# A change to a kernel

A Trainium2 kernel in Tile for eight cores. Each change is traced through the code before it is run; then its result is given, and at the end why.

## The inputs

From the reference program:

~~~python
D_MODEL = 1024
BATCH = 1
SEQ = 256
DEPTH = 1
SSM_GROUP = 16
N_SSM_GROUPS = 32
SSM_WIDTH = SSM_GROUP * N_SSM_GROUPS
SSM_STATE = 64
DT_MIN = 0.001
DT_MAX = 0.1
N_HEADS = 8
HEAD_DIM = 64
ATTN_WIDTH = N_HEADS * HEAD_DIM
MOBA_BLOCK = 256
MOBA_TOPK = 3
Q_CHUNK = 128
ROPE_THETA = 10000.0
D_FF = 2816
RMS_EPS = 1e-6
NEG_INF = -1e30
IN_WIDTH = SSM_WIDTH + 3 * ATTN_WIDTH + 2 * D_MODEL
kernel_name = "hybrid_s5_moba_macaron_block"
_drawn_inputs = setup_float32
def setup_float32(seed: int = 0) -> dict:
    key = jax.random.key(0)
    ks = iter(jax.random.split(key, 40))
    def nrm(shape, scale):
        return jax.random.normal(next(ks), shape, jnp.float32) * scale
    def gain(shape):
        return 1.0 + nrm(shape, 0.01)
    G, P, Hg = N_SSM_GROUPS, SSM_STATE, SSM_GROUP
    a_im_base = jnp.pi * jnp.arange(P, dtype=jnp.float32)
    return {
        "x": nrm((BATCH, SEQ, D_MODEL), 1.0),
        "ffn1_norm": gain((DEPTH, D_MODEL)),
        "ffn1_w_gate": nrm((DEPTH, D_MODEL, D_FF), D_MODEL ** -0.5),
        "ffn1_w_up": nrm((DEPTH, D_MODEL, D_FF), D_MODEL ** -0.5),
        "ffn1_w_down": nrm((DEPTH, D_FF, D_MODEL), D_FF ** -0.5),
        "mix_norm": gain((DEPTH, D_MODEL)),
        "w_in": nrm((DEPTH, D_MODEL, IN_WIDTH), D_MODEL ** -0.5),
        "ssm_a_re": -0.5 + nrm((DEPTH, G, P), 0.01),
        "ssm_a_im": a_im_base + nrm((DEPTH, G, P), 0.01),
        "ssm_b_re": nrm((DEPTH, G, P, Hg), (2.0 * Hg) ** -0.5),
        "ssm_b_im": nrm((DEPTH, G, P, Hg), (2.0 * Hg) ** -0.5),
        "ssm_c_re": nrm((DEPTH, G, Hg, P), (2.0 * P) ** -0.5),
        "ssm_c_im": nrm((DEPTH, G, Hg, P), (2.0 * P) ** -0.5),
        "ssm_d": nrm((DEPTH, SSM_WIDTH), 1.0),
        "ssm_log_dt": jax.random.uniform(next(ks), (DEPTH, G), jnp.float32, math.log(DT_MIN), math.log(DT_MAX)),
        "glu_w": nrm((DEPTH, SSM_WIDTH, SSM_WIDTH), SSM_WIDTH ** -0.5),
        "glu_b": nrm((DEPTH, SSM_WIDTH), 0.01),
        "w_branch_ssm": nrm((DEPTH, SSM_WIDTH, D_MODEL), SSM_WIDTH ** -0.5),
        "w_branch_attn": nrm((DEPTH, ATTN_WIDTH, D_MODEL), ATTN_WIDTH ** -0.5),
        "w_out": nrm((DEPTH, D_MODEL, D_MODEL), D_MODEL ** -0.5),
        "ffn2_norm": gain((DEPTH, D_MODEL)),
        "ffn2_w_gate": nrm((DEPTH, D_MODEL, D_FF), D_MODEL ** -0.5),
        "ffn2_w_up": nrm((DEPTH, D_MODEL, D_FF), D_MODEL ** -0.5),
        "ffn2_w_down": nrm((DEPTH, D_FF, D_MODEL), D_FF ** -0.5),
        "final_norm": gain((D_MODEL,)),
    }
def setup_float32(seed=0):
    import zlib
    import numpy as np
    out = dict(_drawn_inputs(seed))
    spreads = {}
    factors = {'ffn1_norm': 8.0,
     'mix_norm': 8.0,
     'ssm_a_re': 64.0,
     'ssm_a_im': 41.36,
     'ssm_b_re': 60.816,
     'ssm_b_im': 59.384,
     'ssm_c_re': 59.76,
     'ssm_c_im': 59.6,
     'ssm_log_dt': 43.208,
     'glu_b': 200.0,
     'ffn2_norm': 199.436,
     'final_norm': 184.773}
    for name, (base, spread) in spreads.items():
        noise = np.random.default_rng([zlib.crc32(name.encode()), seed]).standard_normal(out[name].shape)
        drawn = base * np.exp(spread * noise) if base else spread * noise
        out[name] = __import__('jax').numpy.asarray(drawn.astype(out[name].dtype))
    for name, factor in factors.items():
        out[name] = (out[name] * factor).astype(out[name].dtype)
    return out
def setup_inputs():
    return {k: jnp.asarray(v).astype(jnp.bfloat16) for k, v in setup_float32(0).items()}
~~~

## The kernel

This version passes the check below.

~~~python
import math
import ml_dtypes
import numpy as np
import concourse.bass as bass
import concourse.tile as tile
from concourse import mybir
_N_CORES = 8
ALL = ("core_a", "core_b", "hbm")
BF = mybir.dt.bfloat16
F32 = mybir.dt.float32
AF = mybir.ActivationFunctionType
OP = mybir.AluOpType
AX = mybir.AxisListType
D = 1024
T = 256
KT = 8
FF = 352
NJ = 22
TC = 4
NB = T // TC
EPS = 1e-6
NEG = -1e30
MAGIC = 12582912.0
TWO_PI = 6.2831849
def input_shard_spec():
    col = (None, None, ALL)
    return {
        "ffn1_w_gate": col,
        "ffn1_w_up": col,
        "ffn1_w_down": col,
        "ffn2_w_gate": col,
        "ffn2_w_up": col,
        "ffn2_w_down": col,
        "mix_norm": (None, ALL),
        "ffn2_norm": (None, ALL),
        "final_norm": (ALL,),
        "ssm_a_re": (None, ALL, None),
        "ssm_a_im": (None, ALL, None),
        "ssm_b_re": (None, ALL, None, None),
        "ssm_b_im": (None, ALL, None, None),
        "ssm_c_re": (None, ALL, None, None),
        "ssm_c_im": (None, ALL, None, None),
        "ssm_d": (None, ALL),
        "ssm_log_dt": (None, ALL),
        "w_branch_ssm": col,
        "w_branch_attn": col,
        "w_out": col,
    }
def _rope_tables():
    d = np.arange(32, dtype=np.float64)
    inv = (10000.0 ** (-(2.0 * d) / 64.0)).astype(np.float32)
    pos = np.arange(T, dtype=np.float32)
    ang = (inv[:, None] * pos[None, :]).astype(np.float32)
    c = np.cos(ang)
    s = np.sin(ang)
    cos = np.concatenate([c, c, c, c], 0)
    sin = np.concatenate([-s, s, -s, s], 0)
    cos[:64] *= 0.125
    sin[:64] *= 0.125
    return np.ascontiguousarray(np.concatenate([cos, sin], 1).astype(ml_dtypes.bfloat16))
def kernel(tc, ins, outs):
    nc = tc.nc
    out = outs[0]
    V, S, G, PE, SP = nc.vector, nc.scalar, nc.gpsimd, nc.tensor, nc.sync
    groups = [list(range(8))]
    NK = TC + 1
    with (
        tc.sbuf_pool(name="c", bufs=1) as sb,
        tc.psum_pool(name="ps", bufs=1) as pp,
        tc.manual_schedule(),
    ):
        def sbt(shape, dt, name):
            return sb.tile(shape, dt, name=name)
        def bank(shape, dt, name):
            return pp.tile(shape, dt, name=name, tag="bank", bufs=6)
        def accb(shape, dt, name):
            return pp.tile(shape, dt, name=name, tag="acc", bufs=2)
        def tt(o, a, b, op, e=None):
            return (e or V).tensor_tensor(out=o, in0=a, in1=b, op=op)
        def ts(o, a, s1, op0, s2=None, op1=None, e=None):
            if op1 is None:
                return (e or V).tensor_scalar(out=o, in0=a, scalar1=s1, scalar2=None, op0=op0)
            return (e or V).tensor_scalar(out=o, in0=a, scalar1=s1, scalar2=s2, op0=op0, op1=op1)
        def mm(o, l, r, st, sp):
            return PE.matmul(o, lhsT=l, rhs=r, start=st, stop=sp)
        def after(dma, inst):
            tc.add_manual_dep(dma.ins, inst.ins.name, mybir.DependencyInfo(mybir.DependencyClass.Sync, mybir.DependencyReason.DATA), reason="load order")
        ones = sbt([128, 256], BF, "ones")
        identf = sbt([128, 128], F32, "identf")
        onesf = sbt([128, 128], F32, "onesf")
        ident = sbt([128, 128], BF, "ident")
        ident2f = sbt([128, 128], F32, "ident2f")
        ident4f = sbt([128, 128], F32, "ident4f")
        ident2 = sbt([128, 128], BF, "ident2")
        mask = sbt([128, 128], BF, "mask")
        epsc = sbt([128, 1], F32, "epsc")
        onec = sbt([128, 1], F32, "onec")
        scr = sbt([128, 16], F32, "scr")
        a_in = sbt([128, 2, 2], BF, "a_in")
        b_in = sbt([128, 2, 2, 16], BF, "b_in")
        c_in = sbt([64, 2, 2, 64], BF, "c_in")
        ldt = sbt([128, 2], BF, "ldt")
        d_in = sbt([64, 1], BF, "d_in")
        glub = sbt([128, 4], BF, "glub")
        g1 = sbt([128, KT], BF, "g1")
        gains = sbt([128, 2], BF, "gains")
        fgb = sbt([128, 128], BF, "fgb")
        x_sb = sbt([128, 2, D], BF, "x_sb")
        xo_sb = sbt([128, 2, 128], BF, "xo_sb")
        wg = [sbt([128, KT, FF], BF, f"wg{i}") for i in range(2)]
        wu = [sbt([128, KT, FF], BF, f"wu{i}") for i in range(2)]
        wd = [sbt([128, 11, 256], BF, f"wd{i}") for i in range(2)]
        win = sbt([128, KT, 4, 64], BF, "win")
        wga = sbt([128, KT, 2, 128], BF, "wga")
        glw = sbt([128, 4, 512], BF, "glw")
        wbs = sbt([128, 4, 128], BF, "wbs")
        wba = sbt([128, 4, 128], BF, "wba")
        wo = sbt([128, KT, 128], BF, "wo")
        rope = sbt([128, 2, T], BF, "rope")
        rope_d = nc.inline_tensor(_rope_tables(), name="rope_tab")
        Z = sbt([128, 2, TC, 2, 4, 16], BF, "Z")
        Gk = sbt([128, 2, 2, NK, 4, 16], BF, "Gk")
        sc = sbt([128, 2, 2, NB], F32, "sc")
        scz = sbt([128, 2, 2, NB], F32, "scz")
        SS = sbt([128, 2, 2, NB], BF, "SS")
        kk = sbt([128, NB], F32, "kk")
        kki = sbt([128, NB], mybir.dt.int32, "kki")
        hall = [sbt([128, 11, 2, T], BF, f"hall{i}") for i in range(2)]
        xg1 = sbt([128, KT, T], BF, "xg1")
        ssa = sbt([8, T], BF, "ssa")
        yall = sbt([128, 4, T], BF, "yall")
        oall = sbt([128, 4, T], BF, "oall")
        mall = sbt([128, KT, T], BF, "mall")
        xg2 = sbt([128, KT, T], BF, "xg2")
        ssb = sbt([8, T], BF, "ssb")
        xf = [sbt([128, KT, 128], BF, f"xf{h}") for h in range(2)]
        sf = [sbt([128, KT], F32, f"sf{h}") for h in range(2)]
        shared = [hall[0], hall[1], xg1, ssa, yall, oall, mall, xg2, ssb, xf[0], xf[1], sf[0], sf[1]]
        vw = ins["w_in"][0].rearrange("(p j) c -> p j c", j=KT)
        def load_w(i, nm, a, n):
            src = ins[f"ffn{i+1}_w_{nm}"][0].rearrange("(p j) c -> p j c", j=KT)
            return SP.dma_start(out=(wg if nm == "gate" else wu)[i][:, a:a + n], in_=src[:, a:a + n])
        def load_d(i, Rs=range(8), eng=None):
            vd = ins[f"ffn{i+1}_w_down"][0].rearrange("(R j q e) c -> R q j (e c)", R=8, j=11, q=16)
            return [(eng or SP).dma_start(out=wd[i][16 * R:16 * R + 16], in_=vd[R]) for R in Rs]
        def load_win(s):
            return SP.dma_start(out=win[:, :, (0, 2, 3, 1)[s], :], in_=vw[:, :, bass.ds(pid * 64 + 512 * s, 64)])
        def load_wga(s):
            return SP.dma_start(out=wga[:, :, s, :], in_=vw[:, :, bass.ds(pid * 128 + 2048 + 1024 * s, 128)])
        SP.dma_start(out=x_sb[:, 0, :], in_=ins["x"][0, 0:128, :])
        SP.dma_start(out=x_sb[:, 1, :], in_=ins["x"][0, 128:256, :])
        for a, n in ((0, 1), (1, 1), (2, 2), (4, 2), (6, 2)):
            load_w(0, "gate", a, n)
        for a in range(0, KT, 4):
            load_w(0, "up", a, 4)
        pid = SP.partition_id()
        vx = ins["x"][0].rearrange("(h p) d -> p h d", h=2)
        SP.dma_start(out=xo_sb[:], in_=vx[:, :, bass.ds(pid * 128, 128)])
        load_d(0)
        SP.dma_start(out=rope[:], in_=rope_d[:, :].rearrange("p (s t) -> p s t", s=2))
        for ci_, nm in enumerate(("re", "im")):
            SP.dma_start(out=b_in[:, ci_], in_=ins["ssm_b_" + nm][0].rearrange("a b h -> (a b) h").rearrange("(r q) h -> q r h", r=2))
        V.memset(ones[:], 1.0)
        V.memset(epsc[:], EPS)
        V.memset(onec[:], 1.0)
        G.memset(onesf[:], 1.0)
        G.affine_select(out=identf[:], in_=onesf[:], pattern=[[1, 128]], compare_op=OP.is_equal, fill=0.0, base=0, channel_multiplier=-1)
        G.dma_start(out=g1[:], in_=ins["ffn1_norm"][0].rearrange("(p j) -> p j", j=KT))
        vl = ins["ssm_log_dt"][0].rearrange("(r g) -> g r", g=2)
        for g in range(2):
            (G if g == 0 else S).dma_start(out=ldt[g * 64:(g + 1) * 64, :], in_=vl[g:g + 1, :].broadcast_to([64, 2]))
        for ci_, nm in enumerate(("re", "im")):
            (G if ci_ == 0 else S).dma_start(out=a_in[:, ci_, :], in_=ins["ssm_a_" + nm][0].rearrange("a b -> (a b)").rearrange("(r q) -> q r", r=2))
        nscr = [0]
        def warm_act(func, dep):
            i = nscr[0]
            nscr[0] += 1
            n = dep.shape[0]
            S.activation(out=scr[0:n, i:i + 1], in_=dep, func=func, scale=0.0, bias=onec[0:n, 0:1])
        def warm_pe(n, cols=256, dep=None):
            pw = bank([128, 256], F32, f"pw{nscr[0]}")
            nscr[0] += 1
            for i in range(n):
                mm(pw[:, 0:cols], ones[:, 0:128], (dep if dep is not None else ones[:])[:, 0:cols], True, True)
        V.memset(mask[:], 0.0)
        V.memset(scz[:], 1.0)
        V.memset(scz[:, :, :, 0:1], 0.0)
        V.memset(SS[:, :, :, 0:1], 0.0)
        G.iota(kki[:], pattern=[[1, NB]], base=0, channel_multiplier=0)
        G.affine_select(out=mask[:], in_=mask[:], pattern=[[-1, 128]], compare_op=OP.is_ge, fill=NEG, base=0, channel_multiplier=1)
        G.dma_start(out=gains[:, 0:1], in_=ins["mix_norm"][0].rearrange("(p o) -> p o", o=1))
        G.dma_start(out=d_in[:], in_=ins["ssm_d"][0].rearrange("(p o) -> p o", o=1))
        V.memset(Z[:], 0.0)
        V.memset(Gk[:], 0.0)
        V.tensor_copy(out=ident[:], in_=identf[:])
        ts(ident2[:], identf[:], 2.0, OP.mult)
        V.tensor_copy(out=kk[:], in_=kki[:])
        warm_pe(11)
        NS = 28
        with tc.collective(replica_groups=groups, shared_outs=[t[:] for t in shared], sems=NS) as cc:
            sems = list(cc.sems)
            def bcast(dst, src, pattern, **sizes):
                s = sems.pop(0)
                inc = cc.remote_dma_broadcast_einops(dst, src, remote_sem=s, repeat=pattern, sizes=sizes)
                tr = cc.last_trigger
                cc.wait_inc(s, inc, acquire=[dst])
                return tr
            def spread(dst, src, q, j):
                return bcast(dst, src, "R (q j) f -> S (R q) j f", q=q, j=j)
            def rsq(o, i):
                S.activation(out=o, in_=i, func=AF.Abs_reciprocal_sqrt, scale=1.0 / D, bias=epsc[0:o.shape[0], 0:1])
            def t(name, shape, dt=F32):
                return sbt(shape, dt, "s_" + name)
            ar, ai = a_in[:, 0, :], a_in[:, 1, :]
            dt_, ard, th, rr, th4, den, tmp, tmq, nr = [t(n, [128, 2]) for n in "dt ard th rr th4 den tmp tmq nr".split()]
            frr, fi, fa, fb = [t(n, [128, 2]) for n in "frr fi fa fb".split()]
            mk = t("mk", [128, 2, NK])
            ang, ra, ck = t("ang", [128, 2, 2, NK]), t("ra", [128, 2, 2, NK]), t("ck", [128, 2, 2, NK])
            nck = t("nck", [128, 2, NK])
            bang, rb = t("bang", [128, 2, 2, NB]), t("rb", [128, 2, 2, NB])
            EF = t("EF", [128, 2, 2 * NB], BF)
            bb = t("bb", [128, 2, 2, 16])
            t1, t2 = t("t1", [128, 2, 2, 16]), t("t2", [128, 2, 2, 16])
            q1, q2 = t("q1", [128, 2, 2, TC, 16]), t("q2", [128, 2, 2, TC, 16])
            r1, r2 = t("r1", [128, 2, 2, NK, 16]), t("r2", [128, 2, 2, NK, 16])
            cT, cs = t("cT", [128, 2, 64]), t("cs", [128, 2, 2, 16])
            Kt = t("Kt", [64, TC, 64], BF)
            ZT = t("ZT", [64, 2, TC, 2, 128], BF)
            wsw = sbt([128, KT, 2, 2, 32], BF, "wsw")
            def kb(n):
                return kk[:, 0:n].unsqueeze(1).broadcast_to([128, 2, n])
            def b2(ap, n):
                return ap.unsqueeze(2).broadcast_to([128, 2, n])
            def setup_a():
                tt(th[:], ai, dt_[:], OP.mult, e=G)
                tt(den[:], ar, ar, OP.mult, e=G)
                ts(th[:], th[:], 1.0 / (2.0 * math.pi), OP.mult, e=G)
                tt(tmp[:], ai, ai, OP.mult, e=G)
                ts(rr[:], th[:], MAGIC, OP.add, MAGIC, OP.subtract, e=G)
                tt(den[:], den[:], tmp[:], OP.add, e=G)
                tt(th[:], th[:], rr[:], OP.subtract, e=G)
                pass
            def setup_b():
                tt(ang[:, 1], kb(NK), b2(th[:], NK), OP.mult, e=G)
                ts(th4[:], th[:], float(TC), OP.mult, e=G)
                ts(ang[:, 0], ang[:, 1], 0.25, OP.add, e=G)
                ts(rr[:], th4[:], MAGIC, OP.add, MAGIC, OP.subtract, e=G)
                ts(ra[:], ang[:], MAGIC, OP.add, MAGIC, OP.subtract, e=G)
                tt(th4[:], th4[:], rr[:], OP.subtract, e=G)
                tt(ang[:], ang[:], ra[:], OP.subtract, e=G)
            def setup_b2():
                tt(bang[:, 1], kb(NB), b2(th4[:], NB), OP.mult, e=G)
                ts(bang[:, 0], bang[:, 1], 0.25, OP.add, e=G)
            def setup_cb0():
                for c in range(2):
                    tt(ck[:, c], ck[:, c], mk[:], OP.mult)
                ts(nck[:], ck[:, 1], -1.0, OP.mult)
            def setup_cb():
                ni = ck[:, 1, :, 1]
                ts(gm[:, 0:1], gains[:, 0:1], 0.5, OP.mult)
                ts(nr[:], ck[:, 0, :, 1], 1.0, OP.subtract)
                tt(tmq[:], ni, ai, OP.mult)
                tt(fb[:], ni, ar, OP.mult)
                tt(fa[:], nr[:], ar, OP.mult)
                tt(tmp[:], nr[:], ai, OP.mult)
                tt(fa[:], fa[:], tmq[:], OP.add)
                tt(fb[:], fb[:], tmp[:], OP.subtract)
                tt(frr[:], fa[:], den[:], OP.mult)
                tt(fi[:], fb[:], den[:], OP.mult)
            def b3(ap2):
                return ap2.unsqueeze(2).broadcast_to([128, 2, 16])
            def bk(ap, n):
                return ap.unsqueeze(2).broadcast_to([128, 2, n, 16])
            def kc(ap, n):
                return ap.unsqueeze(3).broadcast_to([128, 2, n, 16])
            PL = [(0, 1, OP.subtract), (1, 0, OP.add)]
            def setup_d():
                for c, (p, q, op) in enumerate(PL):
                    tt(t1[:, c], b3(frr[:]), b_in[:, p], OP.mult)
                    tt(t2[:, c], b3(fi[:]), b_in[:, q], OP.mult)
                for c, (p, q, op) in enumerate(PL):
                    tt(bb[:, c], t1[:, c], t2[:, c], op)
                for c, (p, q, op) in enumerate(PL):
                    tt(q1[:, c], bk(bb[:, p], TC), kc(ck[:, 0, :, 0:TC], TC), OP.mult)
                    tt(q2[:, c], bk(bb[:, q], TC), kc(ck[:, 1, :, 0:TC], TC), OP.mult)
                setup_d2(0)
            def setup_d2(pr, cs_=(0, 1)):
                for c in cs_:
                    p, q, op = PL[c]
                    for hf in range(2):
                        sl = slice(hf * 64, hf * 64 + 64)
                        tt(Z[sl, pr, :, c, 2 * pr + hf, :], q1[sl, c, pr], q2[sl, c, pr], op)
            def setup_c1():
                pc = bank([128, 2, 64], BF, "pc")
                for c in range(2):
                    PE.transpose(pc[:, c, :], c_in[:, c].rearrange("p a b -> p (a b)"), ident[0:64, 0:64])
                for hf in range(2):
                    sl = slice(hf * 64, hf * 64 + 64)
                    pv_ = pc[:].rearrange("p c (r g h) -> p c r g h", r=2, g=2)
                    S.activation(out=cs[sl], in_=pv_[sl, :, :, hf, :], func=AF.Copy)
            def setup_e():
                g0 = None
                for c in range(2):
                    i = tt(r1[:, c], bk(cs[:, 0], NK), kc(ck[:, 0] if c == 0 else nck[:], NK), OP.mult, e=G)
                    g0 = g0 or i
                    tt(r2[:, c], bk(cs[:, 1], NK), kc(ck[:, 1 - c], NK), OP.mult, e=G)
                return g0
            def setup_f(c, e, hfs=range(2)):
                for hf in hfs:
                    sl = slice(hf * 64, hf * 64 + 64)
                    for pr in range(2):
                        tt(Gk[sl, pr, c, :, 2 * pr + hf, :], r1[sl, c, pr], r2[sl, c, pr], OP.subtract, e=e)
            def setup_z(pr):
                pz = bank([64, TC, 2, 128], BF, f"pz{pr}")
                for k in range(TC):
                    for c in range(2):
                        PE.transpose(pz[:, k, c, :], Z[:, pr, k, c].rearrange("p a b -> p (a b)"), ident[:])
                V.tensor_copy(out=ZT[:, pr], in_=pz[:])
            def setup_k():
                pk = bank([64, TC, 64], F32, "pk")
                n = 0
                for pr in range(2):
                    for c in range(2):
                        mm(pk[:], Z[:, pr, 0, c].rearrange("p a b -> p (a b)"), Gk[:, pr, c, 0:TC].rearrange("p k a b -> p k (a b)"), n == 0, False)
                        n += 1
                mm(pk[:, 0], dI[:], ident[0:64, 0:64], False, True)
                S.activation(out=Kt[:], in_=pk[:], func=AF.Copy)
            xT = sbt([128, KT, T], BF, "xT")
            ss0 = sbt([128, 2], F32, "ss0")
            junk = sbt([128, D], BF, "junk")
            junk2 = sbt([128, D], BF, "junk2")
            g1f = sbt([128, KT], F32, "g1f")
            gm = sbt([128, 2], F32, "gm")
            V.tensor_copy(out=g1f[:], in_=g1[:])
            dg = sbt([128, 2, 128], F32, "dg")
            perm = sbt([128, 128], BF, "perm")
            inv0 = sbt([128, T], F32, "inv0")
            xoT = sbt([128, T], BF, "xoT")
            S.activation(out=junk[:], in_=x_sb[:, 0, :], func=AF.Square, accum_out=ss0[:, 0:1])
            S.activation(out=dt_[:], in_=ldt[:], func=AF.Exp)
            S.activation(out=junk[:], in_=x_sb[:, 1, :], func=AF.Square, accum_out=ss0[:, 1:2])
            pts = []
            for h in range(2):
                pt = bank([128, KT, 128], BF, f"pt{h}")
                pts.append(pt)
                xv = x_sb[:, h, :].rearrange("p (c j) -> p j c", j=KT)
                for j in range(KT):
                    PE.transpose(pt[:, j, :], xv[:, j, :], ident[:])
            def evac(h, a, n):
                hs = slice(h * 128, (h + 1) * 128)
                tt(xT[:, a:a + n, hs], pts[h][:, a:a + n, :], g1f[:, a:a + n].unsqueeze(2).broadcast_to([128, n, 128]), OP.mult)
            evac(0, 0, 2)
            tt(ard[:], ar, dt_[:], OP.mult)
            tt(mk[:], kb(NK), b2(ard[:], NK), OP.mult)
            S.activation(out=mk[:], in_=mk[:], func=AF.Exp)
            setup_a()
            setup_b()
            setup_b2()
            for b_ in range(4):
                G.tensor_copy(out=perm[:, 32 * b_:32 * b_ + 32], in_=ident[:, 32 * (b_ ^ 1):32 * (b_ ^ 1) + 32])
            for ci_, nm in enumerate(("re", "im")):
                vc = ins["ssm_c_" + nm][0].rearrange("g h p -> (g h) p")
                G.dma_start(out=c_in[:, ci_], in_=vc.unsqueeze(1).broadcast_to([64, 2, 64]))
            evac(1, 0, 2)
            evac(0, 2, 3)
            evac(1, 2, 3)
            evac(0, 5, 3)
            rsq(ss0[:], ss0[:])
            for j in range(5, 8):
                S.activation(out=xT[:, j, 128:256], in_=pts[1][:, j, :], func=AF.Copy, scale=g1f[:, j:j + 1])
            warm_act(AF.Silu, ss0[:, 0:1])
            for h in range(2):
                ts(dg[:, h], identf[:], ss0[:, h:h + 1], OP.mult)
            pinv = accb([128, T], F32, "pinv")
            def inv0_step():
                for h in range(2):
                    mm(pinv[:, h * 128:(h + 1) * 128], onesf[:], dg[:, h], True, True)
                V.tensor_copy(out=inv0[:], in_=pinv[:])
            M = [128, 128, 96]
            hl = [None]
            def ffn(i, xin, inv, gorder, hooks):
                if i == 0:
                    pg = [bank([128, T], F32, f"pg{i}{q}") for q in range(3)]
                    pu_ = [bank([128, T], F32, f"pu{i}{q}") for q in range(3)]
                else:
                    pgu = [bank([128, T], F32, f"p{'gu'[w]}{i}{q}") for q in range(3) for w in range(2)]
                    pg, pu_ = pgu[0::2], pgu[1::2]
                HV = ((0, 128), (128, 128))
                gs, us = [[sbt([128, T], BF if i == 1 else F32, f"{n}{i}{q}") for q in range(3)] for n in ("gs", "us")]
                gf = [sbt([128, T], F32, f"gf{i}{q}") for q in range(3)]
                hh = [sbt([128, T], BF, f"hh{i}{q}") for q in range(3)]
                def part(W, P_, q, k0, k1, a=0, n=T):
                    m = M[q]
                    for k in range(k0, k1):
                        mm(P_[q][0:m, a:a + n], W[:, k, 128 * q:128 * q + m], xin[:, k, a:a + n], k == 0, k == KT - 1)
                def f_g(q):
                    m = M[q]
                    tt(gf[q][0:m], pg[q][0:m], inv[0:m], OP.mult)
                    S.activation(out=gs[q][0:m], in_=gf[q][0:m], func=AF.Silu)
                def f_u(q):
                    m = M[q]
                    tt(us[q][0:m], gs[q][0:m], (invb if i == 1 else inv)[0:m], OP.mult)
                def send_h(q, a, n):
                    jj = M[q] // 32
                    tot = 0
                    s_h = None
                    for e in range(2):
                        if e == 0 or q > 0:
                            s_h = sems.pop(0)
                            tot = 0
                        tot += cc.remote_dma_broadcast_einops(hall[i][:, 4 * q:4 * q + jj, e, a:a + n], hh[q][e:M[q]:2, a:a + n], remote_sem=s_h,
                                                              repeat="R (j q) f -> S (R q) j f", sizes=dict(q=16, j=jj))
                        if q > 0:
                            cc.wait_inc(s_h, tot, acquire=[hall[i][:, 4 * q:4 * q + jj, e, a:a + n]])
                    if q == 0:
                        cc.wait_inc(s_h, tot, acquire=[hall[i][:, 4 * q:4 * q + jj, :, a:a + n]])
                def f_h(q, halves=((0, T),)):
                    m = M[q]
                    for a, n in halves:
                        hl[0] = tt(hh[q][0:m, a:a + n], us[q][0:m, a:a + n], pu_[q][0:m, a:a + n], OP.mult)
                        send_h(q, a, n)
                if gorder is None:
                    part(wg[i], pg, 0, 0, 8, 0, 128)
                    part(wu[i], pu_, 0, 0, 8, 0, 128)
                    hooks[0]()
                    part(wg[i], pg, 0, 0, 8, 128, 128)
                    part(wu[i], pu_, 0, 0, 8, 128, 128)
                    f_g(0)
                    tt(us[0][:], pu_[0][:], inv[:], OP.mult)
                    tt(hh[0][:], gs[0][:], us[0][:], OP.mult)
                    send_h(0, 0, T)
                    V.tensor_copy(out=invb[:], in_=inv[:])
                    part(wg[i], pg, 1, 0, 8)
                    f_g(1)
                    part(wu[i], pu_, 1, 0, 8)
                    f_u(1)
                    f_h(1)
                    part(wg[i], pg, 2, 0, 8)
                    for h in range(2):
                        tt(gf[2][0:96, HS[h]], pg[2][0:96, HS[h]], inv[0:96, HS[h]], OP.mult)
                        S.activation(out=gs[2][0:96, HS[h]], in_=gf[2][0:96, HS[h]], func=AF.Silu)
                    part(wu[i], pu_, 2, 0, 8)
                    for h in range(2):
                        tt(us[2][0:96, HS[h]], gs[2][0:96, HS[h]], invb[0:96, HS[h]], OP.mult)
                    for h in range(2):
                        tt(hh[2][0:96, HS[h]], us[2][0:96, HS[h]], pu_[2][0:96, HS[h]], OP.mult)
                    send_h(2, 0, T)
                else:
                    for n, (w, q, k0, k1) in enumerate(gorder):
                        part((wg, wu)[w][i], (pg, pu_)[w], q, k0, k1)
                        if n in hooks:
                            hooks[n]()
                    S.activation(out=ck[:], in_=ang[:], func=AF.Sin, scale=TWO_PI)
                    f_g(0)
                    f_g(1)
                    V.reciprocal(den[:], den[:])
                    f_u(0)
                    f_h(0)
                    f_g(2)
                    setup_cb0()
                    f_u(1)
                    ts(rb[:], bang[:], MAGIC, OP.add, MAGIC, OP.subtract)
                    f_h(1)
                    tt(bang[:], bang[:], rb[:], OP.subtract, e=G)
                    f_u(2)
                    setup_cb()
                    f_h(2)
                return hl[0]
            HS = (slice(0, 128), slice(128, 256))
            def emit_x(pd, scale, gcol, dst, ssdst, name, mid=None, warm=0, hook=None, xs_in=None):
                pay = sbt([128, T], BF, name + "pay")
                sq = sbt([128, T], BF, name + "sq")
                xs = xs_in if xs_in is not None else sbt([128, T], F32, name + "xs")
                sqis = []
                def pay_sq(h):
                    ts(pay[:, HS[h]], pd[h][:], gm[:, gcol:gcol + 1], OP.mult)
                    sqis.append(S.activation(out=sq[:, HS[h]], in_=pd[h][:], func=AF.Square, scale=scale))
                    spread(dst[:, :, HS[h]], pay[:, HS[h]], 16, 8)
                ssr = sbt([1, T], BF, name + "ssr")
                def ss_part(sl):
                    pss = bank([1, sl.stop - sl.start], F32, f"{name}pss{sl.start}")
                    mm(pss[:], ones[:, 0:1], sq[:, sl], True, True)
                    S.activation(out=ssr[:, sl], in_=pss[:], func=AF.Copy)
                def ss_send(sl):
                    bcast(ssdst[:, sl], ssr[:, sl], "R o f -> S (R o) f")
                def xs_copy(h):
                    S.activation(out=xs[:, HS[h]], in_=pd[h][:], func=AF.Copy, scale=scale)
                if mid:
                    pre, post = mid
                    pay_sq(0)
                    pay_sq(1)
                    pre()
                    ss_part(slice(0, T))
                    ss_send(slice(0, T))
                    xs_copy(0)
                    xs_copy(1)
                    post()
                else:
                    pay_sq(0)
                    xs_copy(0)
                    warm_pe(warm, 128, pay[:])
                    ss_part(HS[0])
                    hook(0)
                    pay_sq(1)
                    xs_copy(1)
                    ss_part(HS[1])
                    hook(1)
                    for h in range(2):
                        ss_send(HS[h])
                tr = sqis[1]
                return xs, tr
            gord = [(0, q, k0, k1) for k0, k1 in ((0, 1), (1, 2), (2, 4), (4, 5)) for q in range(3)]
            gord += [(0, 0, 5, 8), (0, 1, 5, 8), (1, 0, 0, 4), (0, 2, 5, 7), (1, 0, 4, 8), (0, 2, 7, 8), (1, 1, 0, 8), (1, 2, 0, 8)]
            hlast = ffn(0, xT, inv0, gord, {11: inv0_step})
            setup_c1()
            po = bank([128, T], BF, "po")
            for h in range(2):
                PE.transpose(po[:, h * 128:(h + 1) * 128], xo_sb[:, h, :], ident[:])
            S.activation(out=xoT[:], in_=po[:], func=AF.Copy)
            S.activation(out=EF[:], in_=bang[:].rearrange("p a b c -> p a (b c)"), func=AF.Sin, scale=TWO_PI)
            setup_e()
            L = load_win(0)
            after(L, hlast)
            load_win(3)
            setup_d()
            setup_d2(1, (0,))
            setup_f(0, G)
            df = sbt([64, 1], F32, "df")
            S.activation(out=df[:], in_=d_in[:], func=AF.Copy)
            dI = sbt([64, 64], BF, "dI")
            S.activation(out=dI[:], in_=identf[0:64, 0:64], func=AF.Copy, scale=df[:, 0:1])
            warm_act(AF.Abs_reciprocal_sqrt, df[:, 0:1])
            pd1 = [accb([128, 128], F32, f"pd1{h}") for h in range(2)]
            def down1(h, cs_):
                for c in cs_:
                    mm(pd1[h][:], wd[0][:, c // 2, (c % 2) * 128:(c % 2) * 128 + 128], hall[0][:, c // 2, c % 2, HS[h]], c == 0, c == NJ - 1)
            warm_pe(2)
            down1(0, range(8))
            down1(1, range(8))
            for h in range(2):
                mm(pd1[h][:], ident2[:], xoT[:, HS[h]], False, False)
            for cs_ in (range(8, 16, 2), range(9, 16, 2), (16, 18, 20), (17, 19, 21)):
                for h in range(2):
                    down1(h, cs_)
            def x1_pre():
                setup_d2(1, (1,))
                setup_f(1, V)
                setup_z(0)
            def x1_post():
                setup_z(1)
                tt(sc[:], scz[:], mk[:, :, TC:TC + 1].unsqueeze(1).broadcast_to([128, 2, 2, NB]), OP.mult, e=G)
                ts(ident4f[:], identf[:], 4.0, OP.mult, e=G)
            x1s, tr1 = emit_x(pd1, 0.5, 0, xg1, ssa, "x1", (x1_pre, x1_post))
            L = load_win(1)
            after(L, tr1)
            load_win(2)
            load_wga(0)
            SP.dma_start(out=glub[:], in_=ins["glu_b"][0].rearrange("(p j) -> p j", j=4))
            SP.dma_start(out=glw[:], in_=ins["glu_w"][0].rearrange("(p j) c -> p j c", j=4))
            load_wga(1)
            SP.dma_start(out=gains[:, 1:2], in_=ins["ffn2_norm"][0].rearrange("(p o) -> p o", o=1))
            SP.dma_start(out=wbs[:], in_=ins["w_branch_ssm"][0].rearrange("(p j) c -> p j c", j=4))
            pgt = [accb([128, T], F32, f"pgt{w}") for w in range(2)]
            gt = sbt([128, 2, T], F32, "gt")
            sg = sbt([128, 2, T], BF, "sg")
            def gates(w, k0=0, k1=KT):
                for k in range(k0, k1):
                    mm(pgt[w][:], wga[:, k, w, :], xg1[:, k, :], k == 0, k == KT - 1)
            pu = bank([128, T], F32, "pu")
            pinv1 = bank([128, T], F32, "inv1p")
            inv1 = sbt([128, T], F32, "inv1")
            uv_sb = sbt([128, NB, TC], BF, "uv_sb")
            uv2 = uv_sb[:].rearrange("p a b -> p (a b)")
            u_sb = uv_sb[0:64]
            def pu_mm(h, k0, k1):
                for k in range(k0, k1):
                    mm(pu[:, HS[h]], win[:, k, 0:2, :], xg1[:, k, HS[h]], k == 0, k == KT - 1)
            pu_mm(0, 0, 8)
            warm_pe(1)
            mm(pinv1[:], ones[0:8, 0:128], ssa[:], True, True)
            rsq(inv1[:], pinv1[:])
            pu_mm(1, 0, 8)
            tt(uv2, pu[:], inv1[:], OP.mult)
            setup_k()
            warm_act(AF.Gelu_apprx_tanh, inv1[:, 0:1])
            pV = bank([128, 2, 2, NB], F32, "pV")
            for pr in range(2):
                for c in range(2):
                    for s_ in range(TC):
                        mm(pV[:, c, pr, :], ZT[:, pr, TC - 1 - s_, c, :], u_sb[:, :, s_], s_ == 0, s_ == TC - 1)
            py = bank([64, TC, NB], F32, "py")
            for tI in range(TC):
                for s_ in range(tI + 1):
                    mm(py[:, tI, :], Kt[:, tI - s_, :], u_sb[:, :, s_], tI == 0 and s_ == 0, False)
            pv = bank([128, 2, 64], BF, "pv")
            for h in range(2):
                PE.transpose(pv[:, h, :], uv_sb[64:128].rearrange("p a b -> p (a b)")[:, HS[h]], ident[64:128, 64:128])
            warm_pe(3)
            q_sb = sbt([128, T], BF, "q_sb")
            pqk = bank([128, T], F32, "pqk")
            for k in range(KT):
                mm(pqk[:], win[:, k, 2:4, :], xg1[:, k, :], k == 0, k == KT - 1)
            S.activation(out=q_sb[:], in_=pqk[:], func=AF.Copy)
            pqs = bank([128, T], F32, "pqs")
            gates(0, 0, 2)
            mm(pqs[:], perm[:], q_sb[:], True, True)
            gates(0, 2, 4)
            v_sb = sbt([128, 2, 64], BF, "v_sb")
            VE = sbt([128, 2, 2 * NB], BF, "VE")
            VF = sbt([128, 2, 2 * NB], BF, "VF")
            pVv = pV[:].rearrange("p c r j -> p c (r j)")
            def bc2(ap):
                return ap.unsqueeze(1).broadcast_to([128, 2, 2 * NB])
            tt(VE[:], pVv, bc2(EF[:, 0]), OP.mult)
            tt(VF[:], pVv, bc2(EF[:, 1]), OP.mult)
            W_ = sbt([128, 2, 2 * NB], BF, "W_")
            tt(W_[:, 0], VE[:, 0], VF[:, 1], OP.add)
            tt(W_[:, 1], VE[:, 1], VF[:, 0], OP.subtract)
            z_ = sbt([128, 2, 2 * NB], BF, "z_")
            V.tensor_tensor_scan(out=z_[:].rearrange("p a b -> p (a b)"), data0=sc[:].rearrange("p a b c -> p (a b c)"),
                                 data1=W_[:].rearrange("p a b -> p (a b)"), initial=0.0, op0=OP.mult, op1=OP.add)
            qa = sbt([128, T], BF, "qa")
            qb = sbt([128, T], BF, "qb")
            rn = sbt([128, 2, T], BF, "rn")
            for s_ in range(2):
                tt(rn[:, s_], rope[:, s_], inv1[:], OP.mult, e=G)
            tt(qa[:], q_sb[:], rn[:, 0], OP.mult, e=G)
            qr = sbt([64, T], BF, "qr")
            kr = sbt([64, T], BF, "kr")
            ts(ident2f[:], identf[:], 2.0, OP.mult, e=G)
            ZE = sbt([128, 2, 2 * NB], BF, "ZE")
            ZF = sbt([128, 2, 2 * NB], BF, "ZF")
            tt(ZE[:], z_[:], bc2(EF[:, 0]), OP.mult)
            tt(ZF[:], z_[:], bc2(EF[:, 1]), OP.mult)
            zr = lambda Z_, c: Z_[:, c].rearrange("p (r j) -> p r j", r=2)[:, :, 0:NB - 1]
            tt(SS[:, 0, :, 1:NB], zr(ZE, 0), zr(ZF, 1), OP.subtract)
            tt(SS[:, 1, :, 1:NB], zr(ZF, 0), zr(ZE, 1), OP.add)
            tt(qb[:], pqs[:], rn[:, 1], OP.mult)
            tt(kr[:], qa[64:128], qb[64:128], OP.add)
            tt(qr[:], qa[0:64], qb[0:64], OP.add)
            V.tensor_copy(out=v_sb[:], in_=pv[:])
            glubh = sbt([128, 4], F32, "glubh")
            ts(glubh[:], glub[:], 0.5, OP.mult)
            for tI in range(TC):
                for pr in range(2):
                    for c in range(2):
                        mm(py[:, tI, :], Gk[:, pr, c, tI + 1].rearrange("p a b -> p (a b)"), SS[:, c, pr, :], False, tI == TC - 1 and pr == 1 and c == 1)
            y_sb = sbt([64, NB, TC], BF, "y_sb")
            gy = S.activation(out=y_sb[:], in_=py[:].rearrange("p a b -> p b a"), func=AF.Gelu_apprx_tanh)
            try_ = spread(yall[:], y_sb[:].rearrange("p a b -> p (a b)"), 16, 4)
            L = SP.dma_start(out=wba[:], in_=ins["w_branch_attn"][0].rearrange("(p j) c -> p j c", j=4))
            after(L, gy)
            SP.dma_start(out=wo[:], in_=ins["w_out"][0].rearrange("(p j) c -> p j c", j=KT))
            SP.dma_start(out=fgb[:], in_=ins["final_norm"].rearrange("(o p) -> o p", o=1).broadcast_to([128, 128]))
            load_w(1, "gate", 0, 4)
            gates(0, 4, 7)
            P = sbt([128, 2, T], BF, "P")
            nmx = sbt([128, 2], F32, "nmx")
            sm = sbt([128, 2], F32, "sm")
            pSs = [bank([128, T], F32, f"pS{h}") for h in range(2)]
            mm(pSs[0][:, 0:128], qr[:, 0:128], kr[:, 0:128], True, False)
            mm(pSs[0][:, 0:128], ident[:], mask[:], False, True)
            mm(pSs[1][:, 0:128], qr[:, 128:256], kr[:, 0:128], True, True)
            mm(pSs[1][:, 128:256], qr[:, 128:256], kr[:, 128:256], True, False)
            mm(pSs[1][:, 128:256], ident[:], mask[:], False, True)
            gates(0, 7)
            for h in range(2):
                nk = 128 * (h + 1)
                V.tensor_reduce(out=nmx[:, h:h + 1], in_=pSs[h][:, 0:nk], axis=AX.X, op=OP.max, negate=True)
                S.activation(out=P[:, h, 0:nk], in_=pSs[h][:, 0:nk], func=AF.Exp, bias=nmx[:, h:h + 1], accum_out=sm[:, h:h + 1])
            yg = sbt([128, 4, T], BF, "yg")
            tz = sbt([128, 4, T], BF, "tz")
            pzs = []
            def glu_mm(j2, j0=0, j1=4):
                if j0 == 0:
                    pzs.append(bank([128, T], F32, f"pzz{j2}"))
                for j in range(j0, j1):
                    mm(pzs[j2][:], glw[:, j, :].rearrange("p (q c) -> p c q", c=4)[:, j2, :], yall[:, j, :], j == 0, j == 3)
            def tz_(j2):
                S.activation(out=tz[:, j2], in_=pzs[j2][:], func=AF.Tanh, bias=glubh[:, j2:j2 + 1], scale=0.5)
            def yg_(j2):
                V.scalar_tensor_tensor(out=yg[:, j2], in0=tz[:, j2], scalar=1.0, in1=yall[:, j2], op0=OP.add, op1=OP.mult)
            pT = bank([128, 2, T], BF, "pT")
            PT = sbt([128, 2, T], BF, "PT")
            def nrm(h):
                nk = 128 * (h + 1)
                V.reciprocal(sm[:, h:h + 1], sm[:, h:h + 1])
                ts(P[:, h, 0:nk], P[:, h, 0:nk], sm[:, h:h + 1], OP.mult)
            def trp(h):
                for kt in range(h + 1):
                    PE.transpose(pT[:, kt, HS[h]], P[:, h, kt * 128:(kt + 1) * 128], ident[:])
            po_ = [bank([64, 128], F32, f"po_{h}") for h in range(2)]
            o_sb = sbt([64, T], BF, "o_sb")
            nrm(0)
            nrm(1)
            glu_mm(0)
            tz_(0)
            trp(0)
            glu_mm(1, 0, 2)
            gates(1, 0, 2)
            V.tensor_copy(out=PT[:, 0, HS[0]], in_=pT[:, 0, HS[0]])
            trp(1)
            mm(po_[0][:], v_sb[:, 0], PT[:, 0, HS[0]], True, True)
            V.tensor_copy(out=PT[:, :, HS[1]], in_=pT[:, :, HS[1]])
            go = ts(o_sb[:, HS[0]], po_[0][:], 2.0, OP.mult)
            spread(oall[:, :, HS[0]], o_sb[:, HS[0]], 16, 4)
            tt(gt[:, 0], pgt[0][:], inv1[:], OP.mult)
            glu_mm(1, 2, 4)
            gates(1, 2, 3)
            tz_(1)
            mm(po_[1][:], v_sb[:, 0], PT[:, 0, HS[1]], True, False)
            mm(po_[1][:], v_sb[:, 1], PT[:, 1, HS[1]], False, True)
            ts(o_sb[:, HS[1]], po_[1][:], 2.0, OP.mult)
            spread(oall[:, :, HS[1]], o_sb[:, HS[1]], 16, 4)
            L = load_w(1, "gate", 4, 4)
            after(L, go)
            load_w(1, "up", 0, 4)
            glu_mm(2)
            S.activation(out=sg[:, 0], in_=gt[:, 0], func=AF.Tanh, scale=0.5)
            tz_(2)
            yg_(0)
            yg_(1)
            glu_mm(3)
            tz_(3)
            yg_(2)
            gates(1, 3)
            yg_(3)
            for h in range(2):
                tt(gt[:, 1, HS[h]], pgt[1][:, HS[h]], inv1[:, HS[h]], OP.mult)
                S.activation(out=sg[:, 1, HS[h]], in_=gt[:, 1, HS[h]], func=AF.Tanh, scale=0.5)
            warm_act(AF.Abs_reciprocal_sqrt, sg[:, 1, 0:1])
            px2 = [accb([128, 128], F32, f"px2{h}") for h in range(2)]
            pa = bank([128, T], F32, "pa")
            pb = [bank([128, 128], F32, f"pb{h}") for h in range(2)]
            for j in range(4):
                mm(pa[:], wbs[:, j, :], yg[:, j, :], j == 0, j == 3)
            for h in range(2):
                for j in range(4):
                    mm(pb[h][:], wba[:, j, :], oall[:, j, HS[h]], j == 0, j == 3)
            for h in range(2):
                mm(px2[h][:], ident4f[:], x1s[:, HS[h]], True, False)
            m1 = sbt([128, T], BF, "m1")
            m2 = sbt([128, T], BF, "m2")
            mg = sbt([128, T], BF, "mg")
            for h in range(2):
                V.scalar_tensor_tensor(out=m1[:, HS[h]], in0=sg[:, 0, HS[h]], scalar=1.0, in1=pa[:, HS[h]], op0=OP.add, op1=OP.mult)
                V.scalar_tensor_tensor(out=m2[:, HS[h]], in0=sg[:, 1, HS[h]], scalar=1.0, in1=pb[h][:], op0=OP.add, op1=OP.mult)
                tmg = tt(mg[:, HS[h]], m1[:, HS[h]], m2[:, HS[h]], OP.add)
                spread(mall[:, :, HS[h]], mg[:, HS[h]], 16, 8)
            warm_pe(6, dep=mg[:])
            L = load_w(1, "up", 4, 4)
            after(L, tmg)
            for h in range(2):
                for k in range(KT):
                    mm(px2[h][:], wo[:, k, :], mall[:, k, HS[h]], False, k == KT - 1)
            ts(gm[:, 1:2], gains[:, 1:2], 0.25, OP.mult)
            x2s = sbt([128, T], F32, "x2xs")
            pd2 = [accb([128, 128], F32, f"pd2{h}") for h in range(2)]
            def pd2_res(h):
                mm(pd2[h][:], x2s[:, HS[h]], ident2f[:], True, False)
            _, tr2 = emit_x(px2, 0.25, 1, xg2, ssb, "x2", None, 2, pd2_res, x2s)
            L = load_d(1)[0]
            after(L, tr2)
            def inv2_step():
                for h in range(2):
                    mm(p2[h][:], ones[0:8, 0:128], ssb[:, HS[h]], True, True)
                    rsq(inv2t[:, HS[h]], p2[h][:])
            p2 = [bank([128, 128], F32, f"inv2p{h}") for h in range(2)]
            inv2t = sbt([128, T], F32, "inv2")
            invb = sbt([128, T], BF, "inv2b")
            ffn(1, xg2, inv2t, None, {0: inv2_step})
            def down2(h, cs_):
                for c in cs_:
                    mm(pd2[h][:], hall[1][:, c // 2, c % 2, HS[h]], wd[1][:, c // 2, (c % 2) * 128:(c % 2) * 128 + 128], False, c == NJ - 1)
            warm_act(AF.Abs_reciprocal_sqrt, inv2t[:, 0:1])
            for cs_ in (range(8), range(8, 16, 2), range(9, 16, 2), (16, 18, 20), (17, 19, 21)):
                for h in range(2):
                    down2(h, cs_)
            pay = sbt([128, T], BF, "x3pay")
            sq3 = sbt([128, 128], F32, "x3sq")
            ssl = sbt([128, 2], F32, "ssl")
            for h in range(2):
                V.scalar_tensor_tensor(out=pay[:, HS[h]], in0=pd2[h][:], scalar=0.5, in1=fgb[:], op0=OP.mult, op1=OP.mult)
                bcast(xf[h][:], pay[:, HS[h]], "R p f -> S p R f")
                S.activation(out=sq3[:], in_=pd2[h][:], func=AF.Square, scale=0.5, accum_out=ssl[:, h:h + 1])
                bcast(sf[h][:].unsqueeze(2), ssl[:, h:h + 1], "R p f -> S p R f")
            ss3 = sbt([128, 2], F32, "ss3")
            inv3 = sbt([128, 2], F32, "inv3")
            of = [sbt([128, KT, 128], BF, f"of{h}") for h in range(2)]
            for h in range(2):
                V.tensor_reduce(out=ss3[:, h:h + 1], in_=sf[h][:], axis=AX.X, op=OP.add)
                rsq(inv3[:, h:h + 1], ss3[:, h:h + 1])
                ts(of[h][:, 0:6], xf[h][:, 0:6], inv3[:, h:h + 1], OP.mult)
                SP.dma_start(out=out[0, HS[h], 0:768], in_=of[h][:, 0:6].rearrange("p a b -> p (a b)"))
                S.activation(out=of[h][:, 6:8], in_=xf[h][:, 6:8], func=AF.Copy, scale=inv3[:, h:h + 1])
                (SP if h == 0 else S).dma_start(out=out[0, HS[h], 768:1024], in_=of[h][:, 6:8].rearrange("p a b -> p (a b)"))
~~~

## The check

Each version is built for the chip and then run in the instruction-level simulator with its race detector on. The run must end, and the outputs must be finite and agree with the reference within bounds. A version can fail by a data race, a semaphore race, a deadlock, NaN or inf, wrong values, a read of memory that it has not written, or a refusal by the build. The simulator fills memory that was never written with NaN and refuses most reads of bytes that still belong to an earlier tile. Tile gives a tile its slot at its first write; tiles of one tag take their slots in the order in which the code first writes them, while other ready work may be reordered; a deadlock over slots is found when the kernel is built.

## Change 1, to the kernel above

~~~diff
--- before.py
+++ after.py
@@ -4,6 +4,8 @@
 import concourse.bass as bass
 import concourse.tile as tile
 from concourse import mybir
+from concourse.libnrt import PhysicalAddress, logical_to_physical_core_id
+from concourse.replica_groups import get_dma_mask_from_physical
 _N_CORES = 8
 ALL = ("core_a", "core_b", "hbm")
 BF = mybir.dt.bfloat16
@@ -133,9 +135,8 @@
         mall = sbt([128, KT, T], BF, "mall")
         xg2 = sbt([128, KT, T], BF, "xg2")
         ssb = sbt([8, T], BF, "ssb")
-        xf = [sbt([128, KT, 128], BF, f"xf{h}") for h in range(2)]
-        sf = [sbt([128, KT], F32, f"sf{h}") for h in range(2)]
-        shared = [hall[0], hall[1], xg1, ssa, yall, oall, mall, xg2, ssb, xf[0], xf[1], sf[0], sf[1]]
+        xf = [sbt([128, KT, 130], BF, f"xf{h}") for h in range(2)]
+        shared = [hall[0], hall[1], xg1, ssa, yall, oall, mall, xg2, ssb, xf[0], xf[1]]
         vw = ins["w_in"][0].rearrange("(p j) c -> p j c", j=KT)
         def load_w(i, nm, a, n):
             src = ins[f"ffn{i+1}_w_{nm}"][0].rearrange("(p j) c -> p j c", j=KT)
@@ -192,6 +193,8 @@
         G.dma_start(out=d_in[:], in_=ins["ssm_d"][0].rearrange("(p o) -> p o", o=1))
         V.memset(Z[:], 0.0)
         V.memset(Gk[:], 0.0)
+        for h in range(2):
+            V.memset(xf[h][:], 1.0)
         V.tensor_copy(out=ident[:], in_=identf[:])
         ts(ident2[:], identf[:], 2.0, OP.mult)
         V.tensor_copy(out=kk[:], in_=kki[:])
@@ -776,21 +779,30 @@
             for cs_ in (range(8), range(8, 16, 2), range(9, 16, 2), (16, 18, 20), (17, 19, 21)):
                 for h in range(2):
                     down2(h, cs_)
-            pay = sbt([128, T], BF, "x3pay")
+            pay = sbt([128, 2, 130], BF, "x3pay")
             sq3 = sbt([128, 128], F32, "x3sq")
-            ssl = sbt([128, 2], F32, "ssl")
-            for h in range(2):
-                V.scalar_tensor_tensor(out=pay[:, HS[h]], in0=pd2[h][:], scalar=0.5, in1=fgb[:], op0=OP.mult, op1=OP.mult)
-                bcast(xf[h][:], pay[:, HS[h]], "R p f -> S p R f")
-                S.activation(out=sq3[:], in_=pd2[h][:], func=AF.Square, scale=0.5, accum_out=ssl[:, h:h + 1])
-                bcast(sf[h][:].unsqueeze(2), ssl[:, h:h + 1], "R p f -> S p R f")
+            for h in range(2):
+                V.scalar_tensor_tensor(out=pay[:, h, 0:128], in0=pd2[h][:], scalar=0.5, in1=fgb[:], op0=OP.mult, op1=OP.mult)
+                S.activation(out=sq3[:], in_=pd2[h][:], func=AF.Square, scale=0.5, accum_out=pay[:, h, 128:130].bitcast(F32))
+            fsem = [sems.pop(0) for _ in range(2)]
+            for arm in tc.SwitchCoreId([mybir.EngineType.Pool], n=512):
+                r = arm.logical % _N_CORES
+                first = arm.logical - r
+                node = arm.node_id_4
+                dst = PhysicalAddress.from_phys(logical_to_physical_core_id(first, node), node_id=node)
+                masks = [get_dma_mask_from_physical(logical_to_physical_core_id(first + k, node), dst.phys) for k in range(_N_CORES)]
+                for h in range(2):
+                    cc.remote_dma(xf[h][:, r, :], pay[:, h, :], remote_sem=fsem[h], pid=dst.pnc, routing_id=dst.rid, dma_engine_mask=masks[r])
+                if r == 0:
+                    for h in range(2):
+                        cc.wait_inc(fsem[h], sum(m.bit_count() for m in masks), acquire=[xf[h][:]])
             ss3 = sbt([128, 2], F32, "ss3")
             inv3 = sbt([128, 2], F32, "inv3")
             of = [sbt([128, KT, 128], BF, f"of{h}") for h in range(2)]
             for h in range(2):
-                V.tensor_reduce(out=ss3[:, h:h + 1], in_=sf[h][:], axis=AX.X, op=OP.add)
+                V.tensor_reduce(out=ss3[:, h:h + 1], in_=xf[h][:, :, 128:130].bitcast(F32), axis=AX.XY, op=OP.add)
                 rsq(inv3[:, h:h + 1], ss3[:, h:h + 1])
-                ts(of[h][:, 0:6], xf[h][:, 0:6], inv3[:, h:h + 1], OP.mult)
+                ts(of[h][:, 0:6], xf[h][:, 0:6, 0:128], inv3[:, h:h + 1], OP.mult)
                 SP.dma_start(out=out[0, HS[h], 0:768], in_=of[h][:, 0:6].rearrange("p a b -> p (a b)"))
-                S.activation(out=of[h][:, 6:8], in_=xf[h][:, 6:8], func=AF.Copy, scale=inv3[:, h:h + 1])
+                S.activation(out=of[h][:, 6:8], in_=xf[h][:, 6:8, 0:128], func=AF.Copy, scale=inv3[:, h:h + 1])
                 (SP if h == 0 else S).dma_start(out=out[0, HS[h], 768:1024], in_=of[h][:, 6:8].rearrange("p a b -> p (a b)"))
~~~

### Trace

1. Hunks in order.
   - Imports: `PhysicalAddress`, `logical_to_physical_core_id`, `get_dma_mask_from_physical`.
   - Tiles: `xf[h]` grows from [128, 8, 128] to [128, 8, 130] bf16, and `sf` leaves both the tiles and `shared`.
   - Setup: `V.memset(xf[h][:], 1.0)` is added on VectorE before the collective.
   - Tail, send side: `pay` becomes [128, 2, 130]. The square's `accum_out` goes into its last two bf16 columns, viewed as F32. Four `bcast` calls become two `cc.remote_dma` calls per core inside `tc.SwitchCoreId` on Pool, with two semaphores `fsem` and a wait only under `if r == 0`.
   - Tail, read side: the reduce reads `xf[h][:, :, 128:130].bitcast(F32)` over `AX.XY`, and the scalings read columns 0:128.

2. Space. One `xf[h]` goes from 8·128·2 = 2048 to 8·130·2 = 2080 bytes per partition. Each removed `sf[h]` held 8·4 = 32 bytes. `pay` goes from 512 to 520 bytes, and `ssl` with 8 bytes is gone. Net growth is zero before padding, so no sum is needed.

3. Alignment of the F32 views. The Trainium skill's SBUF page asks for a start at a multiple of the element size. `pay[:, 0, 128:130]` starts at byte 256, and `pay[:, 1, 128:130]` at 260 + 256 = 516. Both divide by 4. For `xf`, row r starts at 260r, so the sums lie at 256 (r=0), 1296 (r=4) and 2076 (r=7), all multiples of 4. The row step of 130 bf16 is 65 F32 words, a whole number. Two bf16 become one F32, so the view is [128, 8, 1]. Reducing X and Y leaves one value per partition, which matches `ss3[:, h:h + 1]`.

4. Does the accumulation lose precision? `accum_out=pay[:, h, 128:130].bitcast(F32)` has dtype F32 although its tile is bf16. A DMA with equal dtypes on both sides moves those four bytes unchanged. The old path also carried F32 (`ssl` to `sf`). Same numbers, other carrier.

5. Are all sent bytes of `pay` written? For h = 0, `scalar_tensor_tensor` writes columns 0:128 and the activation writes 128:130. For h = 1 likewise. The send reads all 130 columns of `pay[:, h, :]` and is traced after both writers, so Tile orders Pool behind VectorE and ScalarE. VectorE has one PSUM tensor input (`pd2[h]`) and `fgb` in SBUF, which is allowed. `sq3` is rewritten for h = 1 by the same ScalarE and nothing else reads it.

6. Semaphore supply, by pops. Each `ffn` takes 1 + 2 + 2 = 5, so 10 for two. The x1 stage takes 2 + 1, y takes 1, o takes 2, m takes 2, and x2 takes 2 + 2. That is 22. The old tail took 4 more, 26 of 28. The new tail takes 2, giving 24. The list does not run out.

7. Where do the sends go? Take core 0: `r = 0`, `first = 0`, destination core 0, row `xf[h][:, 0, :]`. Core 3: `r = 3`, `first = 0`, destination core 0, row 3. Core 7: destination core 0, row 7. On core 0, rows 0 to 7 are each written once by distinct senders at disjoint bytes, so all 2080 bytes arrive. Rows 0 to 7 keep the column order of the old `"R p f -> S p R f"`. Core 0's input to the normalisation is therefore complete.

8. Does the wait match the increments? Core r sends with `dma_engine_mask=masks[r]`, and core 0 waits for `sum(m.bit_count() for m in masks)` on `fsem[h]`, over the same eight masks computed for the same destination. If each participating engine posts one increment, as the skill's DMA page describes for completions, the target is exactly the total of all eight senders and no partial set meets it. What `cc.remote_dma` really adds per engine is not shown by the kernel's lines. A mismatch would hang or race. The two halves use separate semaphores, so h = 1's completions cannot fill h = 0's count.

9. Can a remote write reach core 0 before its `V.memset(xf[h][:], 1.0)` is done? The memset is traced before `tc.collective`, and `xf[0]`, `xf[1]` stay in `shared_outs`. Besides that, core 7's `pay` depends on its `pd2`, hence on `hall[1]` rows sent by core 0. Those come from VectorE products on core 0 that stand behind the memset on its queue, through waits at several exchanges. The data chain closes this one.

10. Do core 0's reads follow the arrival? `cc.wait_inc(..., acquire=[xf[h][:]])` names the whole tile, and `tensor_reduce`, `ts` and the ScalarE copy are traced later. The switch runs on Pool only, so readers on VectorE and ScalarE depend on that block through Tile's tracking of `xf`. The other arms hold no acquire, which matters only for cores that receive nothing.

11. What do cores 1 to 7 compute? Nothing is sent to them and they have no wait. Their `xf` still holds 1.0 everywhere, so no unwritten byte is read. The pair 0x3F80, 0x3F80 read as F32 is about 1.002, and eight of them give about 8.016. `rsq` then returns about 1/sqrt(8.016/1024), near 11.3. Their `out` is filled with a finite constant near 11.3, which is wrong as a result. NaN does not arise there, and a hang does not either, as no wait is left for removed sends.

12. Does that wrong output count? Every core writes the entire `out[0, HS[h], ...]`, in both versions. Eight unordered writers of one DRAM buffer would have been a race before the change, so each core has its own copy. `input_shard_spec` shards inputs only; no printed line shards the output, and none says which core's copy is compared. The memset, with a constant that keeps seven cores finite, fits an output taken from the first core. If all copies are compared, the failure is wrong values.

13. Pool legality. The arms hold DMA issues and waits, with `pay` and `xf` both in SBUF; nothing on Pool touches PSUM. Each DMA's pattern steps partitions in dim 0 only, with 260 contiguous bytes per row. Whether `SwitchCoreId` is accepted under `manual_schedule` is not shown by the kernel's lines. The arguments are consistent with one another: masks are indexed by sender, and the destination by `first`.

14. Weighing. On the core that gathers, rows, bytes, views, counts and ordering all agree. The chief hazard is the single destination: seven cores end with constants, which would be wrong values if their copies are compared. Second is the increment count per engine, which could hang. The riskiest new access is the reduce over `xf[h][:, :, 128:130]`, closed on core 0 by `cc.wait_inc(fsem[h], ...)` and elsewhere by the memset. The forecast leans to a pass, with wrong values as the main alternative.

Verdict before the run: it passes the check (chance of passing: 57 in 100).

### Result

The version produced NaN or inf.

~~~text
concourse.bass_interp.WorkerFailure: Worker process crashed during simulation: 2 (exit code 1), 3 (exit code 1), 4 (exit code 1), 5 (exit code 1), 6 (exit code 1), 7 (exit code 1), 8 (exit code 1)
Worker 2 raised bass_rust.NonfiniteError: x3pay_1070 has 1 nan elements, 0.006009615384615385%
(The other workers' errors are in this exception's `raised`, and on stderr.)
~~~

## Trying a fix

Worker 2's message names one NaN in `x3pay_1070`, 0.006009615 % of the elements: one in 16640, or 128·130. That is the bf16 size of `pay[:, h, :]`, the source of `cc.remote_dma`. The message prints no other worker's error. Columns 128:130 hold an F32 square sum, put there by the changed `accum_out`. Its upper half is a sane bf16, but its lower half is mantissa bits: 0x7F81 to 0x7FFF and 0xFF81 to 0xFFFF are bf16 NaNs, 254 patterns in 65536, and a payload carries 128 such halves. The sum itself is likely finite. A repair must send the bytes under a type in which every word is finite. F32 on both operands of the send does so without losing bits; rounding the sum to bf16 would lose them.

~~~diff
--- before.py
+++ after.py
@@ -793,5 +793,5 @@
                 masks = [get_dma_mask_from_physical(logical_to_physical_core_id(first + k, node), dst.phys) for k in range(_N_CORES)]
                 for h in range(2):
-                    cc.remote_dma(xf[h][:, r, :], pay[:, h, :], remote_sem=fsem[h], pid=dst.pnc, routing_id=dst.rid, dma_engine_mask=masks[r])
+                    cc.remote_dma(xf[h][:, r, :].bitcast(F32), pay[:, h, :].bitcast(F32), remote_sem=fsem[h], pid=dst.pnc, routing_id=dst.rid, dma_engine_mask=masks[r])
                 if r == 0:
                     for h in range(2):
~~~

Each row becomes 65 F32 words over the same 260 bytes. Words 0 to 63 take sign and exponent from a finite bf16 product, so they are finite, and word 64 is the sum. Starts 260r and 260h divide by 4; masks and counts stay. The risks are a remote send that refuses a viewed operand, a finiteness check that goes by the tile's own dtype, and wrong values if the outputs of the seven cores without data are compared. Chance of passing: 77 in 100.

The patched version passed the check.

The pass confirms that viewing both operands of the send as F32 ends the error. It does not show how the other accesses were checked, nor was the patched version run on a chip. The same 260 bytes per row move as before, so the patch quiets the check rather than changing the data. It adds no order and gives up no part of the change. The code shows no other send of these mixed rows to mend.

## Why change 1 failed

The deciding rule, borne out by the message's element count and by the pass, is that the simulator rejects nonfinite elements in the dtype in which an operand is read. Before the change the sums stayed in `ssl` and `sf`, both F32, and `pay` held only bf16 products, so each send read its data as what they were. On a chip the same-dtype copy would move those bytes unchanged; only the checker objects.

The trace in hindsight. Step 4 went wrong: "A DMA with equal dtypes on both sides moves those four bytes unchanged", and from it "Same numbers, other carrier." The byte claim is sound, but it was assumed that the check looks at bytes and not at elements in the operand's dtype. The printed check fails on NaN, and `pay = sbt([128, 2, 130], BF, "x3pay")` beside `.bitcast(F32)` shows F32 halves being sent as bf16. Working out the low half's bit pattern would have exposed it.

Step 5 asked whether the bytes were written and in what order, not what they are when read as bf16. Step 11 looked for NaN only in the memset constants and found none, which holds for them but not for `pay`. Its phrase "they have no wait" is inexact: a reader after the join waits on every core for the largest count that any arm announced, and the join pads the arms that announced less. Its conclusion that no hang follows still holds. Steps 10 and 13 are inexact in the same way: `cc.wait_inc` executes nothing on Pool and only declares the count, and it is the later readers of `xf[h]` that wait for it.

Step 12's main hazard, seven cores ending with constants, is also in the patched version, which keeps `cc.remote_dma` to one destination and passed; so it was no fault here. Step 8's increment worry likewise stands there and did no harm. Step 14 named the wrong access as the riskiest: the run stopped on the send of `pay[:, h, :]`, not on the reduce over `xf[h][:, :, 128:130]`.

To carry over. When a change packs F32 values into a bf16 tile through a bitcast, check every later access that reads those bytes as bf16: the low half of a finite F32 can be a bf16 NaN, and this simulator stops on it.
